# A change to a kernel

A Trainium2 kernel in raw Bass. Each change is traced through the code before it is run; then its result is given, and at the end why.

## The inputs

From the reference program:

~~~python
D_MODEL = 1024
BATCH = 1
SEQ = 512
DEPTH = 2
DEC_BATCH = 8
DEC_SEQ = 4
PAST_LEN = 4096
PAGE_SIZE = 128
N_A_LAYERS = DEPTH // 2
N_B_LAYERS = DEPTH - N_A_LAYERS
CONV_WIDTH = 31
D_FF = 4 * D_MODEL
N_HEADS = 8
QK_NOPE_DIM = 128
QK_ROPE_DIM = 64
V_HEAD_DIM = 128
Q_LORA = 768
KV_LORA = 256
ROPE_BASE = 10000.0
Q_BLOCK = 128
RMS_EPS = 1e-6
LN_EPS = 1e-5
ATTN_SCALE = (QK_NOPE_DIM + QK_ROPE_DIM) ** -0.5
kernel_name = 'yoco_conformer_conv_mla_decoder_step'
_drawn_inputs = setup_inputs
def setup_inputs(seed: int = 0) -> dict:
    key = jax.random.key(seed)
    ks = iter(jax.random.split(key, 40))
    f32 = jnp.float32
    n_pages = PAST_LEN // PAGE_SIZE
    n_used = DEC_BATCH * n_pages
    n_phys = (n_used * 5) // 4
    def nrm(shape, scale):
        return jax.random.normal(next(ks), shape, f32) * scale
    def gain(shape):
        return 1.0 + nrm(shape, 0.05)
    na, nbl = N_A_LAYERS, N_B_LAYERS
    d = D_MODEL
    page_table = jax.random.permutation(next(ks), n_phys)[:n_used].reshape(DEC_BATCH, n_pages).astype(jnp.int32)
    return {
        'x_prompt': nrm((BATCH, SEQ, d), 1.0),
        'x_sample': nrm((DEC_BATCH, DEC_SEQ, d), 1.0),
        'state_conv': nrm((na, DEC_BATCH, CONV_WIDTH - 1, d), 0.5),
        'cache_ckv': nrm((n_phys, PAGE_SIZE, KV_LORA), 1.0),
        'cache_kpe': nrm((n_phys, PAGE_SIZE, QK_ROPE_DIM), 1.0),
        'page_table': page_table,
        'g_mix': gain((DEPTH, d)),
        'g_ffn': gain((DEPTH, d)),
        'w_up': nrm((DEPTH, d, D_FF), d ** -0.5),
        'w_down': nrm((DEPTH, D_FF, d), 0.5 * D_FF ** -0.5),
        'w_pw1': nrm((na, d, 2 * d), d ** -0.5),
        'b_pw1': nrm((na, 2 * d), 0.02),
        'w_dw': nrm((na, CONV_WIDTH, d), CONV_WIDTH ** -0.5),
        'b_dw': nrm((na, d), 0.02),
        'g_cln': gain((na, d)),
        'b_cln': nrm((na, d), 0.02),
        'w_pw2': nrm((na, d, d), d ** -0.5),
        'b_pw2': nrm((na, d), 0.02),
        'g_kv_in': gain((d,)),
        'w_dkv': nrm((d, KV_LORA), d ** -0.5),
        'g_ckv': gain((KV_LORA,)),
        'w_kr': nrm((d, QK_ROPE_DIM), d ** -0.5),
        'w_uk': nrm((KV_LORA, N_HEADS, QK_NOPE_DIM), KV_LORA ** -0.5),
        'w_uv': nrm((KV_LORA, N_HEADS, V_HEAD_DIM), KV_LORA ** -0.5),
        'w_dq': nrm((nbl, d, Q_LORA), d ** -0.5),
        'g_q': gain((nbl, Q_LORA)),
        'w_uq': nrm((nbl, Q_LORA, N_HEADS * QK_NOPE_DIM), Q_LORA ** -0.5),
        'w_qr': nrm((nbl, Q_LORA, N_HEADS * QK_ROPE_DIM), Q_LORA ** -0.5),
        'w_o': nrm((nbl, N_HEADS * V_HEAD_DIM, d), (N_HEADS * V_HEAD_DIM) ** -0.5),
        'g_final': gain((d,)),
    }
def setup_inputs(seed=0):
    import zlib
    import numpy as np
    out = dict(_drawn_inputs(seed))
    spreads = {}
    factors = {'cache_ckv': 2.77,
     'cache_kpe': 5.254,
     'b_pw1': 2.716,
     'b_cln': 4.382,
     'b_pw2': 2.711,
     'g_q': 8.0}
    for name, (base, spread) in spreads.items():
        noise = np.random.default_rng([zlib.crc32(name.encode()), seed]).standard_normal(out[name].shape)
        drawn = base * np.exp(spread * noise) if base else spread * noise
        out[name] = __import__('jax').numpy.asarray(drawn.astype(out[name].dtype))
    for name, factor in factors.items():
        out[name] = (out[name] * factor).astype(out[name].dtype)
    return out
~~~

## The kernel

This version passes the check below. Parts that the changes do not touch are left out, as marked.

~~~python
from contextlib import ExitStack
import concourse.bass as bass
import numpy as np
from concourse import mybir
F32 = mybir.dt.float32
F32R = mybir.dt.float32r
I32 = mybir.dt.int32
ALU = mybir.AluOpType
ACT = mybir.ActivationFunctionType
AX = mybir.AxisListType
P = 128
D = 1024
DC = D // P
NP = 512
NB, NT = 8, 4
NS = NB * NT
T = NP + NS
HALF = T // 2
# ... lines 19 to 40 left out
NH = 8
ROPE = 64
QL, KL = 768, 256
QC, KC = QL // P, KL // P
PAST, PAGE = 4096, 128
PAGES = PAST // PAGE
RPC = 8
CK = P * RPC
# ... lines 49 to 56 stand in the diff
SK = CK // 2
NSC = NCH // 2
SPB = CPS // 2
TURNED = 2 * NH
# ... lines 61 to 66 stand in the diff
ROPE_BASE = 10000.0
VEC, at = {}, 0
for name, n in (("g_mix0", DC), ("g_ffn0", DC), ("g_kv", DC), ("g_mix1", DC), ("g_ffn1", DC), ("g_final", DC),
                ("b_pw1", 2 * DC), ("b_dw", DC), ("g_cln", DC), ("b_cln", DC), ("b_pw2", DC), ("g_ckv", KC),
                ("g_q", QC), ("w_dw", DC * TAPS)):
    VEC[name] = at
    at += n
NVEC = at
# ... lines 75 to 80 left out
    def __init__(self, eng, sem, lag=0, n=0):
        self.eng, self.sem, self.n = eng, sem, n - lag
# ... lines 83 to 86 left out
class Unit:
    def __init__(self, kind, n, nk, block=None, col=0, c=0, m=P, k0=0):
        self.kind, self.n, self.nk, self.block, self.col, self.c, self.m, self.k0 = kind, n, nk, block, col, c, m, k0
def plan():
    units, blocks = [], []
    def block(name, n, k, cols, dmas=1):
        blocks.append(dict(name=name, n=n, k=k, cols=cols, dmas=dmas, last=None))
        return len(blocks) - 1
    def pairs(kind, count, name=None, key=lambda c: c):
        for c in range(0, count, 2):
            b = block(name or kind, key(c), DC, 2 * P)
            units.extend([Unit(kind, c + j, DC, b, j * P) for j in range(2)])
    def mlp(layer):
        pairs("up", DC, f"up{layer}", lambda c: (0, c))
        for q in range(PAIRS):
            f, c = q // (DC // 2), q % (DC // 2) * 2
            g = layer * PAIRS + q
            b = block(f"up{layer}", (f + 1, c), DC, 2 * P)
            units.extend([Unit("part", g, KH, b, 0), Unit("sum", g, KH, c=1), Unit("part", g, KH, b, 0, k0=KH),
                          Unit("part", g, KH, b, P, k0=KH)] + [Unit("sum", g, KH, c=c) for c in (0, 3, 2)])
            b = block(f"down{layer}", (f, c), DC, 2 * P)
            units.extend([Unit("half", g, KH, b, j * P, k0=k0) for j in range(2) for k0 in (0, KH)])
        pairs("down", DC, f"down{layer}", lambda c: (FB - 1, c))
    for c in range(DC):
        b = block("pw1", c, DC, 2 * P)
# ... lines 112 to 115 left out
    units.append(Unit("kr", 0, DC, block("kr", 0, DC, P, 2), 0))
# ... lines 117 to 119 left out
    for n in range(NH // 2):
        units.append(Unit("qr", n, QC, block("qr", n, QC, P), 0))
        b = block("uq", 2 * n, QC, 2 * P)
# ... lines 123 to 131 left out
    for u, x in enumerate(units):
        if x.block is not None:
            blocks[x.block]["last"] = u
        wide = 1 if x.kind in ("part", "sum", "half", "uk", "uv") else 2
        place += place % wide
        x.place = place % 4
        x.after = None if held[x.place] is None else max(held[x.place:x.place + wide] + [units[u - 1].after or 0])
# ... lines 139 to 142 left out
        if x.kind not in ("part", "sum") and not (x.kind == "half" and x.k0 == 0):
# ... lines 144 to 150 left out
def decoder_program(nc, xT, hist, vecs, diags, cons, rope_tab, rows0, page_rows, page_table, cache_ckv, cache_kT, k_pages, x_keep, w_pw1, w_pw2, w_up, w_down,
                    w_dkv, w_kr, w_dq, w_uq, w_qr, w_uk, w_ukT, w_uv, w_o,
                    o_y, o_convp, o_convs, o_ckv, o_kpe):
    units, blocks = plan()
# ... lines 155 to 159 left out
    U_WO = at_u["wo", 0, 0]
    ML = [U_PW2 + DC, U_WO + DC]
    MB = [units[m].block for m in ML]
    LU = [m + DC for m in ML]
    QB = units[at_u["qr", 0, 0]].block
# ... lines 165 to 168 left out
    with ExitStack() as ctx:
        def sb(name, shape, dt=F32, to=ctx):
            return to.enter_context(nc.sbuf_tensor(name, shape, dt))
        def sem(name):
            return ctx.enter_context(nc.semaphore(name))
        turn_mem = ExitStack()
        rq = sb("rq", [P, NH // 4, 2, NP], F32R, turn_mem)
        ss = sb("ss", [P, SK], F32, turn_mem)
# ... lines 177 to 182 stand in the diff
        shift_mem.close()
        mh, ml = sb("mh", [P, DC, T], F32R), sb("ml", [P, DC, T], F32R)
        raw = sb("raw", [P, 2, DC * 2 * P])
        wh, wl = sb("wh", [P, 2, D], F32R), sb("wl", [P, 2, D], F32R)
        nat3_mem = ExitStack()
        nat3 = sb("nat3", [P, RPC * KL], F32, nat3_mem)
        nat3_mem.close()
        t0, t1 = sb("t0", [P, T]), sb("t1", [P, T])
        sq = sb("sq", [P, 2, T])
        onew_mem = ExitStack()
        onew = sb("onew", [P, 2, KL], F32, onew_mem)
        onew_mem.close()
# ... lines 195 to 197 left out
        qs = sb("qs", [P, KC + 2, NB, NS])
        eps = sb("eps", [P, 3])
        v_new = sb("v_new", [NS, KL])
        k_new = sb("k_new", [P, 3, NS])
        rows = sb("rows", [P, NB, CPS], I32)
        r0 = sb("r0", [P, CPS], I32)
        pages = sb("pages", [NB, PAGES], I32)
        tap_mem = ExitStack()
# ... lines 206 to 208 left out
        tap_mem.close()
        wuv = sb("wuv", [P, KC, NH, P])
        ps = ctx.enter_context(nc.psum_tensor("ps", [P, 8, 512], F32))
        first_half = ExitStack()
        xh = sb("xh", [P, DC, T], F32R, first_half)
        state_mem = ExitStack()
        sc, ss_ = sb("sc", [P, DC, HIST], F32, state_mem), sb("ss_", [P, DC, NB, HIST], F32, state_mem)
        state_mem.close()
        xl = sb("xl", [P, DC, T], F32R, first_half)
        mlp_mem = ExitStack()
        th, tl = sb("th", [P, KH, 4, HALF], F32R, mlp_mem), sb("tl", [P, KH, 4, HALF], F32R, mlp_mem)
        prep_mem = ExitStack()
        tt, bb = sb("tt", [P, 2, 4, HALF], F32, prep_mem), sb("bb", [P, 2, 2, T], F32, prep_mem)
        prep_mem.close()
        mh2, ml2 = sb("mh2", [P, DC, T], F32R, mlp_mem), sb("ml2", [P, DC, T], F32R, mlp_mem)
        ef = sb("ef", [P, HALF], F32, mlp_mem)
        mlp_mem.close()
        conv_mem = ExitStack()
# ... lines 227 to 233 left out
        conv_mem.close()
        att_mem = ExitStack()
        wukT, wuk = sb("wukT", [P, NH, KL], F32, att_mem), sb("wuk", [P, KC, NH, P], F32, att_mem)
# ... lines 237 to 240 left out
        vv = sb("vv", [P, 2, 2, 4, 2 * P], F32R, att_mem)
        pr = sb("pr", [P, 10 * P], F32, att_mem)
        stat = sb("stat", [P, 3, 4], F32, att_mem)
        kv_mem = ExitStack()
        kv, rk = sb("kv", [P, 3, T], F32, kv_mem), sb("rk", [P, T], F32, kv_mem)
        kv_mem.close()
        pth, ptl = sb("pth", [P, 10 * P], F32R, att_mem), sb("ptl", [P, 10 * P], F32R, att_mem)
        att_mem.close()
        first_half.close()
        smp_mem = ExitStack()
        nat0 = sb("nat0", [P, RPC * KL], F32, smp_mem)
        os_ = sb("os_", [P, KC, NH, NS], F32, smp_mem)
        sb("xh_rest", [P, DC * T - RPC * KL - KC * NH * NS], F32, smp_mem)
        nat1 = sb("nat1", [P, RPC * KL], F32, smp_mem)
        small_mem = ExitStack()
# ... lines 256 to 260 left out
        e_g = sb("e_g", [NS, SETS + 1, SPB, 2], F32, small_mem)
        e_m, e_d = sb("e_m", [NS, 3], F32, small_mem), sb("e_d", [NS, SETS + 1, SPB], F32, small_mem)
        e_w, e_t = sb("e_w", [NS, SETS + 1, SPB], F32, small_mem), sb("e_t", [NS, SETS + 1, SPB], F32, small_mem)
        small_mem.close()
        sb("xl_rest", [P, DC * T - RPC * KL], F32, smp_mem)
        nat2, nat4 = sb("nat2", [P, RPC * KL], F32, smp_mem), sb("nat4", [P, RPC * KL], F32, smp_mem)
        kp = sb("kp", [P, 2, RPC * ROPE], F32, smp_mem)
        sb("rope_rest", [P, 2 * T - 2 * RPC * ROPE], F32, smp_mem)
# ... lines 269 to 274 stand in the diff
        yo = sb("yo", [P, DC, T], F32, last_mem)
        last_mem.close()
        s_vec, s_con, s_hist, s_idx, s_att = (sem(n) for n in ("s_vec", "s_con", "s_hist", "s_idx", "s_att"))
        s_x = [sem(f"s_x{i}") for i in range(4)]
        w_in = [sem("w_in0"), sem("w_in1")]
        w_first, s_wdw = sem("w_first"), sem("s_wdw")
        w_hi, w_lo = sem("w_hi"), sem("w_lo")
        mm, freed = sem("mm"), sem("freed")
# ... lines 283 to 298 left out
        state_out = sem("state_out")
        rot, cos_out, rq_out = sem("rot"), sem("cos_out"), sem("rq_out")
        kcopy = sem("kcopy")
        vn_mm, k_hi, v_hi = sem("vn_mm"), sem("k_hi"), sem("v_hi")
        sc_mm, sc_max, pr_exp, pr_out = sem("sc_mm"), sem("sc_max"), sem("pr_exp"), sem("pr_out")
        pt_mm, pt_hi, pt_lo = sem("pt_mm"), sem("pt_hi"), sem("pt_lo")
        pv_mm, pv_hi, pv_lo = sem("pv_mm"), sem("pv_hi"), sem("pv_lo")
        qa_mm = sem("qa_mm")
# ... lines 307 to 312 stand in the diff
        s_pages = sem("s_pages")
        kt_mm, kt_act, kt_dve = sem("kt_mm"), sem("kt_act"), sem("kt_dve")
        ks_mm, ks_max, ks_exp = sem("ks_mm"), sem("ks_max"), sem("ks_exp")
        kp_mm, kp_out = sem("kp_mm"), sem("kp_out")
        ko_mm, ko_out = sem("ko_mm"), sem("ko_out")
        n_mm, n_max, n_exp, n_pt, n_out = (sem(n) for n in ("n_mm", "n_max", "n_exp", "n_pt", "n_out"))
        zeros = sem("zeros")
        e_in, e_diff, e_exp, e_fold, e_sum, e_mm, e_out = (
# ... lines 321 to 329 left out
        dve_low = (U_PW2 + 2, U_WO + 2, LD[1] + DC - 1)
# ... lines 331 to 333 left out
        PARTS = (slice(0, 2 * P), slice(2 * P, T))
        PART_BLOCKS = ((0, 1), (2, 3, 4))
        PART_ROOTS = (slice(0, 2), slice(2, 5))
# ... lines 337 to 339 left out
        SQUARES = sum(NORMS) - 2
        def last_out(i, h):
            return ps[:, bank_of(LD[1] + DC - 2 + i) + h, 0:PARTS[h].stop - PARTS[h].start]
        def last_square(i, h):
            return sq[:, (SQUARES + i) % 2, PARTS[h]]
        def mask_prompt(i):
            return con[:, CON["mask"] + 384 - P * i:CON["mask"] + 512]
        def latents(j):
            return (nat0, nat1, nat2, nat3, nat4, nat5, nat6)[NAT_SLOT[j]][:, :]
        def rotaries(j):
            m = KEY_SLOT[j]
# ... lines 351 to 357 stand in the diff
            same = [k for k in range(j) if slots[k] == slots[j]]
            return same[-1] if same else None
        def fills(slots, j):
            return sum(slots[k] == slots[j] for k in range(j + 1))
        def rotary_stack(n):
            return (xh[:, QC + n, 0:NP], xl[:, QC + n, 0:NP]) if n < 2 else (rq[:, n - 2, 0, :], rq[:, n - 2, 1, :])
        mask_new = con[:, CON["maskn"]:CON["maskn"] + 2 * NS].rearrange("p (a b) -> p a b", a=2)
        def halves(ap):
# ... lines 366 to 372 left out
        TA, TB = slice(0, HALF), slice(HALF, T)
# ... lines 374 to 380 left out
        def f32(ap):
            return ap.bitcast(F32)
# ... lines 383 to 391 left out
        blocks5 = [slice(j * P, (j + 1) * P) for j in range(4)] + [slice(T - P, T)]
# ... lines 393 to 396 left out
        def folded_at(b):
            return ps[:, 3, KL:KL + KC * NS] if b < NH // SPB - 1 else ps[:, 5, 0:KC * NS]
        def scores_at(i, par):
            return ps[:, 2 + par, (1 - par) * KL:(1 - par) * KL + SK // 2] if i < NH else ps[:, 3 + par, 0:SK // 2]
        def all_scores(i):
            flat = ps[:, :, :].rearrange("p a b -> p (a b)")
            return flat[:, 2 * 512 + KL:2 * 512 + KL + SK].rearrange("p (a b) -> p a b", a=2) if i < NH else ps[:, 3:5, 0:SK // 2]
        def probs_at(i):
            return ps[:, 2 if i < NH - 1 else 5, :]
        def values_at(i):
            return ps[:, 3, KL:2 * KL] if i < NH - 1 else ps[:, 6, 0:KL]
# ... lines 408 to 410 left out
        TGROUPS = [slice(0, 4 * P), slice(4 * P, 7 * P), slice(7 * P, 10 * P)]
# ... lines 412 to 418 left out
        def weight_raw(u):
# ... lines 420 to 424 left out
            if un.kind == "sum":
                return wsum[:, un.c, :, :]
            b = blocks[un.block]
            if b["name"] == "pw1":
                return raw[:, un.block % 2, :].rearrange("p (j c m) -> p j c m", j=2, c=DC)[:, un.col // P, :, :]
            place = raw[:, un.block % 2, 0:b["k"] * b["cols"]].rearrange("p (c m) -> p c m", c=b["k"])
            return place[:, un.k0:un.k0 + un.nk, un.col:un.col + P]
        def pair_raw(layer, q):
            n = MB[layer] + DC // 2 + 2 * q
            place = raw[:, n % 2, :].rearrange("p (c m) -> p c m", c=DC)
            return (place[:, 0:KH, 0:P], place[:, KH:DC, 0:P], place[:, 0:KH, P:2 * P], place[:, KH:DC, P:2 * P])
        PROJ = [at_u["uq", h, 0] for h in range(NH)]
# ... lines 437 to 439 left out
        block = ctx.enter_context(nc.Block())
        @block.sync
        def _(sp):
            def place_of(n):
                b = blocks[n]
                return raw[:, n % 2, 0:b["k"] * b["cols"]].rearrange("p (c m) -> p c m", c=b["k"])
            def load(n):
                b, name, i = blocks[n], blocks[n]["name"], blocks[n]["n"]
                if n >= 2:
                    sp.wait_ge(w_lo, blocks[n - 2]["last"] + 1)
                    un = units[blocks[n - 2]["last"]]
                    if un.kind == "part":
                        sp.wait_ge(w_sum_dve, 2 * un.n + 2)
                        sp.wait_ge(w_sum_pool, 2 * un.n + 2)
                if name == "pw1":
                    sp.dma_start(raw[:, n % 2, :], w_pw1[i]).then_inc(w_in[n % 2], 16)
                    return
                if name == "kr":
                    parts = [(j * ROPE, w_kr) for j in range(2)]
                elif name[:2] == "up":
                    parts = [(0, w_up[int(name[2])][:, i[0] * D + i[1] * P:i[0] * D + (i[1] + 2) * P])]
                elif name[:4] == "down":
                    parts = [(0, w_down[int(name[4])][i[0] * D:(i[0] + 1) * D, i[1] * P:(i[1] + 2) * P])]
                elif name == "dkv":
                    parts = [(0, w_dkv)]
                else:
                    w = dict(pw2=w_pw2, dq=w_dq, uq=w_uq, qr=w_qr, wo=w_o)[name]
                    parts = [(0, w[:, i * P:i * P + b["cols"]])]
                for col, w in parts:
                    sp.dma_start(place_of(n)[:, :, col:col + w.shape[1]],
                                 w.rearrange("(c p) m -> p c m", p=P)).then_inc(w_in[n % 2], 16)
            def sequence_page(n):
# ... lines 472 to 478 stand in the diff
                last = before(KEY_SLOT, j)
                if last is None:
                    sp.wait_ge(pv_mm, NH)
                else:
                    sp.wait_ge(ks_mm, last // 2 + 1)
                sp.wait_ge(k_seq[j // CPS], 16 * PAGES)
                sp.dma_start(rotaries(j), k_pages[j, :, 0, :]).then_inc(k_late[KEY_SLOT[j]], 16)
            def shift(c):
# ... lines 487 to 495 left out
            def first_block(j):
                at = slice(units[j].col * DC, (units[j].col + P) * DC)
                sp.dma_start(raw[:, 0, at], w_pw1[0, :, at]).then_inc((w_first, w_in[0])[j], 16)
# ... lines 499 to 507 left out
            load(1)
# ... lines 509 to 513 left out
            load(2)
            load(3)
            shift(0)
            for n in range(4, MB[0] + FB * DC - 2):
                if n < DC + 3:
                    shift(n - 3)
                if n == units[U_PW2].block + 3:
# ... lines 521 to 523 left out
                load(n)
# ... lines 525 to 533 left out
            load(MB[0] + FB * DC - 2)
            sp.dma_start(wuv[:, :, :, :], w_uv.rearrange("(c p) h v -> p c h v", p=P)).then_inc(s_att, 16)
            sp.dma_start(wukT[:, :, :], w_ukT).then_inc(s_att, 16)
            load(MB[0] + FB * DC - 1)
            for n in range(MB[0] + FB * DC, units[U_WO].block):
                if blocks[n]["name"] == "qr" and blocks[n]["n"] == 0:
                    sp.wait_ge(freed, units[LD[0] + DC - 1].done)
                    sp.dma_start(x_keep, x[:, :, :]).then_inc(x_kept, 16)
                    sp.wait_ge(src, FB * DC + 3)
                    sp.dma_start(o_ckv, kv[:, 0:KC, :]).then_inc(s_out, 16)
                    sp.dma_start(o_kpe, kv[0:ROPE, KC, :]).then_inc(s_out, 16)
                load(n)
                if n < QB:
                    for i in range(LATE_PAGES):
                        sequence_page(EARLY_PAGES * (MB[0] + FB * DC - DC - 5) + LATE_PAGES * (n - MB[0] - FB * DC) + i)
            last_pages = list(range(EARLY_PAGES * (MB[0] + FB * DC - DC - 5) + LATE_PAGES * (QB - MB[0] - FB * DC), NB * PAGES))
            for i in range(NH):
                if i > 0:
# ... lines 552 to 564 stand in the diff
            sp.wait_ge(e_mm, NB)
            sp.wait_ge(ko_mm, 1 + NSC)
            sp.dma_start(x[:, 3:DC, :], x_keep[:, 3:DC, :]).then_inc(x_back[1], 16)
            for n in range(units[U_WO].block + 3, len(blocks)):
                load(n)
            for h in range(2):
                for c in range(DC):
                    sp.wait_ge(y_out, h * DC + c + 1)
                    sp.dma_start(o_y[:, c, PARTS[h]], yo[:, c, PARTS[h]]).then_inc(s_out, 16)
            sp.wait_ge(s_out, 64 + 32 * DC)
        @block.gpsimd
        def _(pool):
            pf = nc.gpsimd
            def low(u):
# ... lines 579 to 583 left out
                pf.tensor_tensor(weight(wl, u), weight_raw(u), f32(weight(wh, u)), ALU.subtract).then_inc(w_lo, 1)
            def third_sum(layer, q):
# ... lines 586 to 590 left out
                pf.tensor_tensor(wsum[:, S3, :, :], a11, a21, ALU.subtract).then_inc(w_sum_pool, 1)
            def fourth_sum(layer, q):
                pool.wait_ge(w_sum_dve, 2 * (layer * PAIRS + q) + 2)
                a11, a12, a21, a22 = pair_raw(layer, q)
                pf.tensor_tensor(wsum[:, S4, :, :], a12, wsum[:, S2, :, :], ALU.subtract).then_inc(w_sum_pool, 1)
# ... lines 596 to 615 left out
            pf.memset(qs[64:128, KC, :, :], 0.0).then_inc(zeros, 1)
            pool.wait_ge(zeros, 1)
            pf.memset(qs[0:64, KC + 1, :, :], 0.0).then_inc(zeros, 1)
            pool.wait_ge(zeros, 2)
            pool.wait_ge(s_idx, 32)
            pf.tensor_scalar(rows[:, :, :], rows[:, :, :], float(ROWS), None, ALU.mult).then_inc(pool_at, 1)
            pool.wait_ge(pool_at, 1)
            for b in range(NB):
                pf.tensor_tensor(rows[:, b, :], rows[:, b, :], r0[:, :], ALU.add).then_inc(pool_at, 1)
# ... lines 625 to 627 left out
            for n in range(DC - LATER - 1, DC - 1):
                pool.wait_ge(sq_out, DC + n + 1)
                pool.wait_ge(sq_used, DC + n)
                pf.tensor_tensor(acc2[:, :], acc2[:, :], sq[:, (DC + n) % 2, :], ALU.add).then_inc(sq_used, 1)
            low(2 * DC)
            low(2 * DC + 1)
            for c in range(ML_POOL):
                pool.wait_ge(hi, DC + c + 1)
                pf.tensor_tensor(ml[:, c, :], v[:, c, :], f32(mh[:, c, :]), ALU.subtract).then_inc(lo, 1)
# ... lines 637 to 639 left out
            ck = cache_ckv.rearrange("n (s r) l -> (n s) (r l)", r=RPC)
            def gather(j):
                last = before(NAT_SLOT, j)
                if last is not None:
                    pool.wait_ge(ko_mm, 1 + last // 2 + 1)
                at = rows[:, j // CPS, j % CPS:j % CPS + 1]
                pf.indirect_dma_start(latents(j), None, ck, bass.IndirectOffsetOnAxis(ap=at, axis=0)
                                      ).then_inc(c_in[NAT_SLOT[j]], 16)
            def rotary_keys(j):
                pool.wait_ge(k_seq[j // CPS], 16 * PAGES)
# ... lines 650 to 661 stand in the diff
            pool.wait_ge(pool_at, 1 + NB)
            pool.wait_ge(mm, PROJ[NH - 1] + 1)
            gather(0)
            gather(1)
            pool.wait_ge(qa_mm, 1)
            gather(2)
            pool.wait_ge(kcopy, 2 + 4 * NH // 2)
            gather(3)
            pf.memset(e_g[:, SETS, :, 0], -BIG).then_inc(zeros, 1)
            pool.wait_ge(zeros, 3)
            pf.memset(e_g[:, SETS, :, 1], 0.0).then_inc(zeros, 1)
            pool.wait_ge(zeros, 4)
            for h in range(1, NH):
                low(UK[h])
# ... lines 676 to 683 stand in the diff
                    pool.wait_ge(w_lo, UK[NH - 1] + 1)
                    gather(TURNED)
                if h > 1:
                    gather(2 * h)
                    gather(2 * h + 1)
            pool.wait_ge(ks_mm, NH)
            rotary_keys(TURNED)
            rotary_keys(TURNED + 1)
            gather(TURNED + 1)
            gather(TURNED + 2)
            pool.wait_ge(pv_mm, NH)
            for j in range(TURNED + 3, NCH):
                gather(j)
            low(U_WO)
            low(U_WO + 1)
            for u in range(U_WO + 2, ML[1]):
                low(u)
            mlp(1)
        @block.scalar
        def _(act):
# ... lines 704 to 710 left out
            def high(u):
                un = units[u]
                if un.kind == "sum":
# ... lines 714 to 717 left out
                elif un.block is None:
# ... lines 719 to 721 left out
                else:
                    act.wait_ge(w_in[un.block % 2], blocks[un.block]["landed"])
# ... lines 724 to 726 left out
            def ahead(u):
                for n in FOLLOW.get(u, ()):
                    if not u < U_WO <= n:
# ... lines 730 to 741 left out
            def rotate(u):
                for k in range(3 if u == QR[0] else 4):
                    to, of = slice(32 * k, 32 * k + 32), slice(32 * (k ^ 1), 32 * (k ^ 1) + 32)
# ... lines 745 to 882 left out
            root_of(KL, 0, rk[:, :])
# ... lines 884 to 888 left out
            for part in (slice(0, 64), slice(64, P)):
                at = slice(0, 2) if part.start == 0 else slice(2, 4)
# ... lines 891 to 898 left out
            def rotary_split(n):
                src_()
                if n >= 2:
                    act.wait_ge(x_kept, 16)
# ... lines 903 to 905 left out
            def rotary_samples(n):
# ... lines 907 to 909 left out
                for e in range(2):
                    for half in range(2):
                        af.activation(
                            qs[64 * half:64 * half + 64, KC + half, :, NT * (2 * n + e):NT * (2 * n + e + 1)],
                            t0[64 * e:64 * e + 64, NP:T].rearrange("p (b t) -> p b t", t=NT),
                            ACT.Copy).then_inc(kcopy, 1)
            def project(h):
                act.wait_ge(mm, PROJ[h] + 1)
                split_hi(halves(mh[:, h, :]), acc_of(PROJ[h]))
# ... lines 919 to 921 left out
            def values_high(n, a):
# ... lines 923 to 925 left out
                af.activation(vv[:, n % 2, 0, 2 * a:2 * a + 2, :].rearrange("p a b -> p (a b)"),
                              ps[:, bank_of(u), :], ACT.Copy).then_inc(v_hi, 1)
            max_, pt_, pv_ = Seq(act, sc_max), Seq(act, pt_mm), Seq(act, pv_mm)
            def queries_s():
                act.wait_ge(qa_mm, 1)
                for c in range(KC):
                    af.activation(qs[:, c, :, :].rearrange("p b (h t) -> p h b t", t=NT),
                                  ps[:, 3, c * NH * NS:(c + 1) * NH * NS].rearrange("p (h b t) -> p h b t", h=NH, t=NT), ACT.Copy).then_inc(kcopy, 1)
            def keys(i, groups):
# ... lines 935 to 941 stand in the diff
                for i in (3, 2, 1, 0):
                    max_()
                    p = pr[:, POFF[i]:POFF[i] + P * (i + 1)]
                    af.activation(p, p, ACT.Exp, bias=stat[:, 0, i:i + 1], scale=-1.0,
                                  accum_out=stat[:, 1, i:i + 1]).then_inc(pr_exp, 1)
            ahead(U_DQ + QC - 1)
            keys_high(0)
            act.wait_ge(freed, units[U_DQ + QC - 1].done)
# ... lines 950 to 955 left out
            af.activation(v_new[:, :], ps[0:NS, 5, 0:KL], ACT.Copy).then_inc(kcopy, 1)
# ... lines 957 to 960 left out
            ahead(PROJ[0])
            rotary_samples(0)
            project(1)
            ahead(PROJ[1])
            for n in range(1, NH // 2):
# ... lines 966 to 968 left out
                ahead(PROJ[2 * n])
                rotary_samples(n)
                project(2 * n + 1)
                ahead(PROJ[2 * n + 1])
# ... lines 973 to 1024 left out
            for i in range(NH, NSC):
# ... lines 1026 to 1033 left out
                if i == NSC - 3:
                    high(U_WO)
                    high(U_WO + 1)
# ... lines 1037 to 1039 left out
            for c in range(DC):
                new_x(U_WO + c, xh2, "g_ffn1")
# ... lines 1042 to 1067 left out
        @block.vector
        def _(dve):
# ... lines 1070 to 1382 left out
            for part, at in ((slice(64, P), 0), (slice(0, 64), 3)):
# ... lines 1384 to 1443 left out
            def project(h):
                u = PROJ[h]
# ... lines 1446 to 1450 left out
                khi_()
                df.tensor_tensor(knl[:, :], ps[:, bank_of(UK[h]), :], f32(knh[:, :]), ALU.subtract).then_inc(freed, 1)
            def values_low(n, a):
                vhi_()
                high, low_ = (vv[:, n % 2, k, 2 * a:2 * a + 2, :].rearrange("p a b -> p (a b)") for k in range(2))
                df.tensor_tensor(low_, ps[:, bank_of(UV[n][a]), :], f32(high), ALU.subtract).then_inc(freed, 1)
            sc_, exp_, pth_, pvh_ = Seq(dve, sc_mm), Seq(dve, pr_exp), Seq(dve, pt_hi), Seq(dve, pv_hi)
            def keys(i, groups):
# ... lines 1459 to 1465 stand in the diff
                return pr[:, POFF[i]:POFF[i] + P * (i + 1)]
            def softmax():
                for i in (3, 2, 1, 0):
                    sc_()
                    df.tensor_tensor_reduce(out=prob(i), in0=ps[:, SBANK[i], 0:P * (i + 1)], in1=mask_prompt(i), scale=NSC_Q[:, i:i + 1], scalar=BIG,
                                            op0=ALU.add, op1=ALU.min, accum_out=stat[:, 0, i:i + 1]).then_inc(sc_max, 1)
            def normed():
                exp_(4)
# ... lines 1474 to 1502 left out
            def spread_weights(b):
                for s in range(SETS):
                    df.tensor_scalar(wd[NS * s:NS * (s + 1), 0:SPB], e_w[:, s, :], e_m[:, 2:3], None, ALU.mult).then_inc(e_fold, 1)
                g = slice(NS * (b % SETS), NS * (b % SETS + 1))
                df.tensor_scalar(wd[g, SPB:SPB + 1], e_w[:, SETS, 0:1], e_m[:, 2:3], None, ALU.mult).then_inc(e_fold, 1)
            def weighted_sum(b):
                g = slice(NS * (b % SETS), NS * (b % SETS + 1))
# ... lines 1510 to 1528 left out
            def cached_max(i):
                dve.wait_ge(ks_mm, i + 1)
# ... lines 1531 to 1535 left out
            def new_max():
                dve.wait_ge(n_mm, 1)
                link(df.tensor_tensor(sn[:, :, :], ps[:, 3, KL:KL + 2 * NS].rearrange("p (a b) -> p a b", a=2), mask_new, ALU.min))
# ... lines 1539 to 1573 left out
            for i in range(NH, NSC):
# ... lines 1575 to 1586 left out
            values_out(NSC - 1)
# ... lines 1588 to 1590 left out
            for c in range(DC):
                if c in (0, 3):
                    dve.wait_ge(x_back[c // 3], 16)
                new_x(U_WO + c, xl2, xh2, "g_ffn1")
# ... lines 1595 to 1625 left out
        @block.tensor
        def _(pe):
# ... lines 1628 to 1634 left out
            def product(u, ah, al, fresh=False, cols=None, norm_at=None, early_at=None, low_at=None):
# ... lines 1636 to 1638 left out
                cols = cols or [(h, slice(h * HALF, (h + 1) * HALF), HALF) for h in range(2)]
                for k in range(nk):
# ... lines 1641 to 1650 left out
                    for n, (w, a) in enumerate(((hw, ah), (hw, al), (lw, ah))):
                        for bank, part, width in cols:
# ... lines 1653 to 1655 left out
            def sums():
                nsum[0] += 1
                pe.wait_ge(sq_used, sum(NORMS[:nsum[0]]))
# ... lines 1659 to 1662 left out
            def query_sums():
                nsum[0] += 1
                pe.wait_ge(sq_used, sum(NORMS[:nsum[0]]))
# ... lines 1666 to 1729 left out
            def spread(to, a):
                for j in range(5):
                    at = slice(0, P) if j < 4 else slice(P - NS, P)
# ... lines 1733 to 1818 left out
            whole = [(0, slice(0, NP), NP)]
            def keys_product(h):
                product(UK[h], kh, kl, cols=whole)
# ... lines 1822 to 1831 left out
            def scores(h):
# ... lines 1833 to 1836 left out
                for i in (3, 2, 1, 0):
                    if i == 0 and h > 0:
                        pe.wait_ge(pv_lo, h)
                    q, n = slice(i * P, (i + 1) * P), P * (i + 1)
# ... lines 1841 to 1846 left out
                    tf.matmul(out, qr, kr[:, 2 - e, 0:n], start=False, stop=True).then_inc(sc_mm, 1)
# ... lines 1848 to 1857 left out
            def outputs(h):
                pe.wait_ge(freed, units[UV[h // 2][1]].done)
                for j in range(4):
                    if j < 3:
                        pe.wait_ge(pt_lo, 3 * h + j + 1)
                    at = slice(TOFF[j], TOFF[j] + TW[j])
                    out = ps[:, 7, j * P:NP]
                    vh, vl = (vv[:, (h // 2) % 2, k, j, (h % 2) * P:(h % 2 + 1) * P] for k in range(2))
# ... lines 1866 to 1869 left out
            def queries_s():
                pe.wait_ge(freed, units[PROJ[NH - 1]].done)
                for c in range(KC):
                    for h in reversed(range(NH)):
                        g = max(h - WIDE // NS + 1, 0)
                        m = tf.matmul(ps[:, 3, (c * NH + g) * NS:(c * NH + h + 1) * NS], wukT[:, h, c * P:(c + 1) * P],
                                      acc[:, g * NS:(h + 1) * NS], start=True, stop=True)
                m.then_inc(qa_mm, 1)
            def keys(i, groups):
# ... lines 1879 to 1889 stand in the diff
                        a = latents(j)[:, (2 * q + k // 2) * KL + (k % 2) * P:(2 * q + k // 2) * KL + (k % 2 + 1) * P]
                        m = tf.transpose(keys_at(n)[:, q * P:(q + 1) * P], a, ident)
                    m.then_inc(kt_mm, 1)
            lo_(7)
            keys_product(0)
            values_product(0, 0)
            lo_(2)
            product(QR[0], xh, xl, low_at=QC - 1)
# ... lines 1898 to 1901 left out
            product(PROJ[0], xh, xl)
            product(PROJ[1], xh, xl)
            for n in range(1, NH // 2):
                product(QR[n], xh, xl)
                product(PROJ[2 * n], xh, xl)
                product(PROJ[2 * n + 1], xh, xl)
# ... lines 1908 to 1911 left out
            def rotary_scores(i):
                b = i // SPB
                if i > 0:
                    pe.wait_ge(ks_exp, i)
                if 0 < i <= NH:
                    pe.wait_ge(kp_out, i)
                    pe.wait_ge(ko_out, i)
                if SPB < i <= NH and i % SPB == 0:
                    pe.wait_ge(e_out, (i - 1) // SPB)
                for s in range(SETS):
                    j = 2 * i + s // 2
                    if s % 2 == 0:
                        if j < TURNED + 2:
                            pe.wait_ge(k_in[KEY_SLOT[j]], 16 * fills(KEY_SLOT, j))
                        else:
                            pe.wait_ge(k_late[KEY_SLOT[j]], 16 * fills(KEY_SLOT[TURNED + 2:], j - TURNED - 2))
                    for par in range(2):
                        rows_ = slice(ROPE * par, ROPE * (par + 1))
# ... lines 1930 to 1950 stand in the diff
                            m = tf.matmul(scores_at(i, par)[NS * s:NS * (s + 1)].rearrange("p (q g s) -> p q g s", q=2, s=ROWS), qs[:, c, b, :],
                                          page_order(turned_latents(2 * i + s // 2, par, c), s), start=False, stop=(c == KC - 1))
                m.then_inc(ks_mm, 1)
            def scores_new():
                for n in range(2):
                    for c in range(3):
                        m = tf.matmul(ps[:, 3, KL + n * NS:KL + (n + 1) * NS], qs[:, c, SETS * n:SETS * (n + 1), :].rearrange("p a q -> p (a q)"),
                                      k_new[:, c, :], start=(c == 0), stop=(c == 2))
# ... lines 1959 to 1965 left out
            def values_new():
                pe.wait_ge(n_out, 1)
                for n in range(2):
                    m = tf.matmul(ps[:, 3, n * KL:(n + 1) * KL], pn[:, n, :], v_new[:, :], start=True, stop=True)
# ... lines 1970 to 1974 left out
                for c in range(KC):
                    m = tf.matmul(folded_at(b)[:, c * NS:(c + 1) * NS], oc[:, (SPB * b + 1) % SETS, c * P:(c + 1) * P], ident4[:, 0:NS], start=True, stop=True)
                m.then_inc(e_mm, 1)
            def probs_turned(i):
                pe.wait_ge(ks_exp, i + 1)
                for q in range(SETS):
                    m = tf.transpose(probs_at(i)[:, q * P:(q + 1) * P], ss[:, q * P:(q + 1) * P], ident)
                m.then_inc(kp_mm, 1)
# ... lines 1983 to 1990 stand in the diff
                        r = 2 * (2 * (s % 2) + q % 2) + q // 2
                        m = tf.matmul(values_at(i)[NS * s:NS * (s + 1)], pts[:, q, NS * s:NS * (s + 1)],
                                      latents(2 * i + s // 2)[:, r * KL:(r + 1) * KL], start=(q == 0), stop=(q == SETS - 1))
                m.then_inc(ko_mm, 1)
            def out_first(u, ks):
                if ks[0] == 0:
                    begin(u)
                hw, lw = weight(wh, u), weight(wl, u)
# ... lines 1999 to 2009 left out
            for h in range(NH):
# ... lines 2011 to 2014 left out
                turned_scores(h)
# ... lines 2016 to 2028 left out
                outputs(h)
                if h == 0:
                    values_new()
                if h > SPB and h % SPB == 1:
                    pe.wait_ge(ko_out, h + 1)
                    folded(h // SPB - 1)
                probs_turned(h)
            keys(NH, (2,))
# ... lines 2037 to 2045 stand in the diff
                    out_first(U_WO, range(3))
                if i % SPB == 1:
                    folded(i // SPB - 1)
                keys(i + 1, range(5, 7))
                if i % SPB == 1:
                    pe.wait_ge(e_out, i // SPB)
                probs_turned(i)
                keys(i + 1, (7,))
            out_first(U_WO, range(3, 6))
            values(NSC - 1)
            out_first(U_WO, range(6, DC))
            out_first(U_WO + 1, range(3))
            folded(NB - 1)
            out_first(U_WO + 1, range(3, 4))
            pe.wait_ge(e_out, NB)
            pe.wait_ge(kp_out, NSC)
# ... lines 2062 to 2067 left out
            out_first(U_WO + 1, range(4, DC))
            pe.wait_ge(s_lo, 1)
            for c in range(2):
                out_second(U_WO + c)
            for c in range(2, DC):
                product(U_WO + c, mh, ml)
# ... lines 2074 to 2089 left out
            def broadcast(h):
                pe.wait_ge(f_recip, h + 1)
                for i, j in enumerate(PART_BLOCKS[h]):
                    at = slice(0, P) if j < 4 else slice(P - NS, P)
# ... lines 2094 to 2111 left out
def kernel(x_prompt, x_sample, state_conv, cache_ckv, cache_kpe, page_table, g_mix, g_ffn, w_up, w_down,
# ... lines 2113 to 2133 left out
    rows0 = np.tile((np.arange(P) % ROWS)[:, None], (1, CPS))
    table = n(page_table)
    def turn(cache, c):
        keys = n(cache).reshape(-1, ROWS, RPC // 2, 2, c, n(cache).shape[-1] // c)
        keys = keys.transpose(0, 3, 5, 4, 2, 1) if c == 1 else keys.transpose(0, 5, 3, 4, 2, 1)
        return keys.reshape(keys.shape[0], P, -1, PAGE // 2)
# ... lines 2140 to 2146 left out
    ins = dict(
# ... lines 2148 to 2150 left out
        page_rows=np.repeat(table.reshape(NB, CPS, PPC).transpose(2, 0, 1), ROWS, 0), page_table=table,
# ... lines 2152 to 2160 left out
    at = 1 + list(ins).index("cache_kT")
    aps[at:at] = [nc.dram_tensor("k_pages", (NCH, P, PIECES, PPC * PAGE // 2), F32, kind="Internal").ap(),
# ... lines 2163 to 2167 left out
    ckv = r["o_ckv"].transpose(2, 1, 0).reshape(T, KL)
    kpe = r["o_kpe"].T
    return (y[:NP][None], y[NP:].reshape(NB, NT, D),
# ... lines 2171 to 2173 left out
            ckv[NP:].reshape(NB, NT, KL), kpe[NP:].reshape(NB, NT, ROPE))
~~~

## The check

Each version is built for the chip and then run in the instruction-level simulator with its race detector on. The run must end, and the outputs must be finite and agree with the reference within bounds. A version can fail by a data race, a semaphore race, a deadlock, NaN or inf, wrong values, a read of memory that it has not written, or a refusal by the build. The simulator fills memory that was never written with NaN and refuses most reads of bytes that still belong to an earlier tile.

## Change 1, to the kernel above

~~~diff
--- before.py
+++ after.py
@@ -49,8 +49,7 @@
 CPS = PAST // CK
 NCH = NB * CPS
 CB = 7
-ORDER = (0, 2, 4, 6, 1, 3, 5, 7)
-NG = len(ORDER)
+NG = 2 * 4
 ROWS = PAGE // RPC
 PPC = PAGES // CPS
 SETS = 4
@@ -61,6 +60,10 @@
 NAT_SLOT = [j % 4 if j < TURNED else (4, 0, 1, 5, 6, 2, 3)[(j - TURNED) % CB] for j in range(NCH)]
 KEY_SLOT = [j % 2 if j < TURNED + 2 else (2, 3, 4, 5, 6, 0, 1)[(j - TURNED - 2) % CB] for j in range(NCH)]
 PIECES = 1 + 2 * KC
+LOAD_AT = TURNED + 8
+LOADED = (28, 29, 30, 31)
+ORDERS = {i: [g for g in (0, 2, 4, 6, 1, 3, 5, 7) if 2 * i + g // 4 not in LOADED] for i in range(NH, NSC)}
+FIRST = {i: sum(len(ORDERS[k]) for k in range(NH, i)) for i in range(NH, NSC + 1)}
 SCALE = float((P + ROPE) ** -0.5)
 BIG, MASKED = 3.0e38, 1.0e35
 RMS_EPS, LN_EPS = 1e-6, 1e-5
@@ -177,6 +180,10 @@
         pts = sb("pts", [P, SETS, P], F32, turn_mem)
         oc = sb("oc", [P, SETS, KL], F32, turn_mem)
         turn_mem.close()
+        keys_mem = ExitStack()
+        keys_x = sb("keys_x", [P, RPC * KL], F32, keys_mem)
+        early_keys = sb("early_keys", [P, RPC * KL], F32, keys_mem)
+        keys_mem.close()
         x = sb("x", [P, DC, T])
         shift_mem = ExitStack()
         shifted = sb("shifted", [P, SLOTS, GROUPS, SPAN], F32, shift_mem)
@@ -269,6 +276,7 @@
         kt = sb("kt", [P, NG, SK], F32, smp_mem)
         nat5, nat6 = sb("nat5", [P, RPC * KL], F32, smp_mem), sb("nat6", [P, RPC * KL], F32, smp_mem)
         kp2 = sb("kp2", [P, CB - 2, RPC * ROPE], F32, smp_mem)
+        keys_pr = sb("keys_pr", [P, RPC * KL], F32, smp_mem)
         smp_mem.close()
         last_mem = ExitStack()
         xh2, xl2 = sb("xh2", [P, DC, T], F32R, last_mem), sb("xl2", [P, DC, T], F32R, last_mem)
@@ -307,6 +315,7 @@
         c_in = [sem(f"c_in{i}") for i in range(CB)]
         k_in = [sem(f"k_in{i}") for i in range(CB)]
         k_late = [sem(f"k_late{i}") for i in range(CB)]
+        t_late = {j: sem(f"t_late{j}") for j in LOADED}
         t_keys = [sem(f"t_keys{i}") for i in range(2)]
         x_kept, x_back = sem("x_kept"), [sem("x_back0"), sem("x_back1")]
         k_seq = [sem(f"k_seq{b}") for b in range(NB)]
@@ -351,7 +360,15 @@
             return kp[:, m, :] if m < 2 else kp2[:, m - 2, :]
         def turned_latents(j, par, c):
             n = (2 * par + c) * PPC * PAGE // 2
-            return f32(raw[:, j % 2, n:n + PPC * PAGE // 2])
+            return turned_buffer(j)[:, n:n + PPC * PAGE // 2]
+        def turned_buffer(j):
+            if j < 2:
+                return (early_keys[:, :], f32(vv[:, 1, :, :, :].rearrange("p a b c -> p (a b c)")))[j]
+            if j < NCH - 4:
+                return f32(raw[:, j // 2 % 2 if j > TURNED else j % 2, :])
+            if j < NCH - 2:
+                return (keys_x, keys_pr)[j % 2][:, :]
+            return kt[:, 4 * (j % 2):4 * (j % 2) + 4, :].rearrange("p g c -> p (g c)")
         def page_order(keys_, s):
             return keys_.rearrange("p (g q s) -> p q g s", g=PPC, s=ROWS)[:, 2 * (s % 2):2 * (s % 2) + 2]
         def before(slots, j):
@@ -472,7 +489,7 @@
                 b, p = n // PAGES, n % PAGES
                 page = sp.value_load(pages[b:b + 1, p:p + 1], min_val=0, max_val=cache_kT.shape[0] - 1)
                 j, w = n // PPC, PAGE // 2
-                np_ = PIECES if j < TURNED else 1
+                np_ = PIECES if j < TURNED or j in LOADED else 1
                 sp.dma_start(k_pages[j, :, 0:np_, n % PPC * w:(n % PPC + 1) * w],
                              cache_kT[bass.ds(page, 1), :, 0:np_, :].rearrange("n p e c -> (n p) e c")).then_inc(k_seq[b], 16)
             def rotary_keys(j):
@@ -552,13 +569,27 @@
                     sp.wait_ge(ks_mm, i)
                 for n in last_pages[i::NH]:
                     sequence_page(n)
+            def turned_keys(j):
+                sp.wait_ge(k_seq[j // CPS], 16 * PAGES)
+                sp.dma_start(turned_buffer(j), k_pages[j, :, 1:PIECES, :].rearrange("p e c -> p (e c)")).then_inc(t_late[j], 16)
             for j in range(TURNED + 2, NCH):
-                if j == NCH - 4:
+                if j == LOAD_AT:
                     sp.wait_ge(ks_mm, NH)
-                    load(units[U_WO].block)
-                    load(units[U_WO].block + 1)
+                    for k in LOADED:
+                        if k < NCH - 4:
+                            turned_keys(k)
+                    turned_keys(NCH - 4)
+                    turned_keys(NCH - 3)
                 rotary_keys(j)
-            sp.wait_ge(sc_mm, 4 * NH)
+            for k in range(2):
+                for j in LOADED:
+                    if j < NCH - 4 and j // 2 % 2 == k:
+                        sp.wait_ge(ks_mm, j // 2 + 1)
+                load(units[U_WO].block + k)
+            sp.wait_ge(ks_mm, NSC - 2)
+            turned_keys(NCH - 2)
+            turned_keys(NCH - 1)
+            sp.wait_ge(ks_mm, NSC - 1)
             sp.dma_start(x[:, 0:3, :], x_keep[:, 0:3, :]).then_inc(x_back[0], 16)
             load(units[U_WO].block + 2)
             sp.wait_ge(e_sum, NB)
@@ -650,12 +681,18 @@
                 pf.dma_start(rotaries(j), k_pages[j, :, 0, :]).then_inc(k_in[KEY_SLOT[j]], 16)
             def turned_keys(j):
                 pool.wait_ge(k_seq[j // CPS], 16 * PAGES)
-                pf.dma_start(f32(raw[:, j % 2, :]), k_pages[j, :, 1:PIECES, :].rearrange("p e c -> p (e c)")).then_inc(t_keys[j % 2], 16)
+                pf.dma_start(turned_buffer(j), k_pages[j, :, 1:PIECES, :].rearrange("p e c -> p (e c)")).then_inc(t_keys[j % 2], 16)
             for u in range(LD[0] + DC, UK[1]):
                 low(u)
+                if u == PROJ[2]:
+                    pool.wait_ge(x_kept, 16)
+                    turned_keys(0)
+                    turned_keys(1)
             pool.wait_ge(w_lo, PROJ[NH - 1] + 1)
-            turned_keys(0)
-            turned_keys(1)
+            for k in range(2):
+                pool.wait_ge(t_keys[k], 16)
+            turned_keys(2)
+            turned_keys(3)
             pool.wait_ge(freed, units[QR[NH // 2 - 1]].done)
             rotary_keys(0)
             rotary_keys(1)
@@ -676,8 +713,9 @@
                 if (h + 1) // 2 < NH // 2:
                     low(UV[(h + 1) // 2][(h + 1) % 2])
                 pool.wait_ge(ks_mm, h)
-                turned_keys(2 * h)
-                turned_keys(2 * h + 1)
+                if h > 1:
+                    turned_keys(2 * h)
+                    turned_keys(2 * h + 1)
                 rotary_keys(2 * h)
                 rotary_keys(2 * h + 1)
                 if h == NH - 1:
@@ -935,7 +973,9 @@
                 if i >= NSC:
                     return
                 for g in groups:
-                    n = NG * (i - NH) + g
+                    if g >= len(ORDERS[i]):
+                        return
+                    n = FIRST[i] + g
                     act.wait_ge(kt_mm, n + 1)
                     af.activation(kt[:, g, :], keys_at(n), ACT.Copy).then_inc(kt_act, 1)
             def softmax():
@@ -1459,7 +1499,9 @@
                 if i >= NSC:
                     return
                 for g in groups:
-                    n = NG * (i - NH) + g
+                    if g >= len(ORDERS[i]):
+                        return
+                    n = FIRST[i] + g
                     dve.wait_ge(kt_mm, n + 1)
                     df.tensor_copy(kt[:, g, :], keys_at(n)).then_inc(kt_dve, 1)
             def prob(i):
@@ -1879,11 +1921,13 @@
                 if i >= NSC:
                     return
                 for o in groups:
-                    g = ORDER[o]
+                    if o >= len(ORDERS[i]):
+                        return
+                    g = ORDERS[i][o]
                     j, k = 2 * i + g // 4, g % 4
                     if k == 0:
                         pe.wait_ge(c_in[NAT_SLOT[j]], 16 * fills(NAT_SLOT, j))
-                    n = NG * (i - NH) + o
+                    n = FIRST[i] + o
                     if n >= 4:
                         pe.wait_ge((kt_act, kt_dve)[n % 2], (n - 4) // 2 + 1)
                     for q in range(4):
@@ -1930,21 +1974,31 @@
                         tf.matmul(scores_at(i, par)[NS * s:NS * (s + 1)].rearrange("p (q g s) -> p q g s", q=2, s=ROWS), qs[rows_, KC + par, b, :],
                                   page_order(rotaries(j)[rows_, :], s), start=True, stop=False)
             def latent_scores(i, c):
-                b = i // SPB
-                pe.wait_ge(kt_act, 4 * (i - NH) + (2, 4)[c])
-                pe.wait_ge(kt_dve, 4 * (i - NH) + (2, 4)[c])
+                b, last = i // SPB, (FIRST[i] + len(ORDERS[i]) * (c + 1) // KC) // 2
+                pe.wait_ge(kt_act, last)
+                pe.wait_ge(kt_dve, last)
+                if c == 0 and 2 * i + 1 in LOADED:
+                    pe.wait_ge(t_late[2 * i + 1], 16)
                 for par in range(2):
                     for s in range(SETS):
-                        cols = slice((s % 2) * SK // 2, (s % 2 + 1) * SK // 2)
-                        m = tf.matmul(scores_at(i, par)[NS * s:NS * (s + 1)], qs[:, c, b, :], kt[:, ORDER.index(4 * (s // 2) + 2 * par + c), cols],
-                                      start=False, stop=(c == KC - 1))
+                        j, g = 2 * i + s // 2, 4 * (s // 2) + 2 * par + c
+                        out, q = scores_at(i, par)[NS * s:NS * (s + 1)], qs[:, c, b, :]
+                        if j in LOADED:
+                            m = tf.matmul(out.rearrange("p (q g s) -> p q g s", q=2, s=ROWS), q, page_order(turned_latents(j, par, c), s),
+                                          start=False, stop=(c == KC - 1))
+                        else:
+                            cols = slice((s % 2) * SK // 2, (s % 2 + 1) * SK // 2)
+                            m = tf.matmul(out, q, kt[:, ORDERS[i].index(g), cols], start=False, stop=(c == KC - 1))
                 if c == KC - 1:
                     m.then_inc(ks_mm, 1)
             def turned_scores(i):
                 b = i // SPB
                 rotary_scores(i)
                 for k in range(2):
-                    pe.wait_ge(t_keys[k], 16 * (i + 1))
+                    if i < NH:
+                        pe.wait_ge(t_keys[k], 16 * (i + 1))
+                    else:
+                        pe.wait_ge(t_late[2 * i + k], 16)
                 for c in range(KC):
                     for par in range(2):
                         for s in range(SETS):
@@ -1983,8 +2037,8 @@
             def values(i):
                 pe.wait_ge(kp_out, i + 1)
                 pe.wait_ge(ko_out, i + 1)
-                if i < NH:
-                    for j in (2 * i, 2 * i + 1):
+                for j in (2 * i, 2 * i + 1):
+                    if j < TURNED or j in LOADED:
                         pe.wait_ge(c_in[NAT_SLOT[j]], 16 * fills(NAT_SLOT, j))
                 for q in range(SETS):
                     for s in range(SETS):
@@ -2037,9 +2091,12 @@
             pe.wait_ge(pv_lo, NH)
             keys(NH, range(3, 8))
             for i in range(NH, NSC):
-                rotary_scores(i)
-                for c in range(KC):
-                    latent_scores(i, c)
+                if len(ORDERS[i]) > 0:
+                    rotary_scores(i)
+                    for c in range(KC):
+                        latent_scores(i, c)
+                else:
+                    turned_scores(i)
                 values(i - 1)
                 keys(i + 1, range(5))
                 if i == NSC - 1:
~~~

### Trace

1. Hunks in order.
 - ORDER becomes the dict ORDERS, and NG = 8.
 - LOAD_AT = 24, LOADED = (28..31) and FIRST are new.
 - `keys_x` and `early_keys` are new tiles sharing bytes with `x` and the turn tiles. `keys_pr` is new at the end of smp_mem.
 - `t_late[28..31]` are new semaphores.
 - `turned_buffer(j)` replaces `raw[:, j % 2]`.
 - `sequence_page` copies all PIECES for LOADED chunks.
 - The sync tail has new loads, and `sc_mm` is no longer waited on.
 - gpsimd loads chunks 0 and 1 early, then 2 and 3, and skips h = 1.
 - `keys` on three engines uses ORDERS and FIRST.
 - `latent_scores`, `turned_scores`, `values` and the PE loop gain branches.

2. Constants. CPS = 4, NCH = 32, NSC = 16, TURNED = 16, PIECES = 5, SK = 512. ORDERS[8..13] have 8 entries each; ORDERS[14] and ORDERS[15] are empty. FIRST is 0, 8, ..., 40 for i = 8..13, then 48, 48, 48. Buffers:
 - j = 0: early_keys
 - j = 1: `vv[:, 1]` (2*4*256 = 2048 floats)
 - j = 2..15: raw[j % 2]
 - j = 28: keys_x
 - j = 29: keys_pr
 - j = 30, 31: kt[0:4], kt[4:8] (2048 floats each)

 Each load is 4*512 = 2048 floats per partition, so the shapes match.

3. Placement at the turn tiles. rq takes 2048 floats, ss 512, pts 512 and oc 1024: 4096 in all, under x's 4352. So keys_x lies on rq, and early_keys on ss, pts and oc exactly. There is no growth here.

4. Does early_keys overwrite a live x? gpsimd writes after `low(PROJ[2])` and `x_kept >= 16`. sync issues the x_keep copy before loading qr 0. `low` follows the high part of PROJ[2]. wh has two places, so that high part follows products on normalized queries, which need everything derived from x. The x readers are finished. The pool wait makes no cycle, since sync issues the copy before the blocks that `low(PROJ[2])` needs. `k_seq[0]` needs sequence 0's 32 pages. They are therefore issued earlier.

5. Are ss, pts and oc written before chunk 0 has been read? The score maximum waits `ks_mm >= i + 1`, and ss, pts and oc follow scores 0. turned_scores(0) has read early_keys when ks_mm reaches 1. Closed for the visible writers.

6. Is `vv[:, 1]` free until turned_scores(0)? Its first writers are `values_high(1, a)` and `values_low(1, a)`, after the products of UV[1]. Head 2 is its first user, and gpsimd's low for UV[1][0] comes at h = 1. The PE call of that product is in left-out lines around `turned_scores(h)`. If it follows turned_scores(0), in-order matmul completion closes the overwrite, as the Trainium skill (TensorE: Matmul & The Clock Gate) states. Printed lines show no earlier use. The earlier MLP and conv tiles at these bytes are finished by PROJ[2].

7. t_keys counts. Chunks 0 and 1 give 16 each; gpsimd waits 16 on both before issuing 2 and 3. PE at i = 0 waits 16 and at i = 1 waits 32. At h = 2 gpsimd waits ks_mm 2, which implies PE has passed 32, then loads 4 and 5 into raw. At h = 7 the eighth load gives 128, and i = 7 waits 128. No two DMAs are in flight on one t_keys semaphore. This matches the warning in the Trainium skill (DMA: Bandwidth & Descriptors) that two DMAs sharing a semaphore can fill a count early. Chunks 2 and 3 still wait `w_lo >= PROJ[NH-1] + 1` before using raw.

8. Sync tail.
 - j = 18..22 wait `pv_mm >= 8`. j = 24 waits ks_mm 8, then loads 28 and 29.
 - rq under keys_x: scores(7) precede outputs(7) on PE, so pv_mm 8 covers the dropped `sc_mm` wait.
 - keys_pr lies past kp2. Any bytes of vv, pr, stat, pth or ptl there are finished by pv_mm 8 too.
 - k_pages pieces 1..4 of 28..31 are written by the changed `np_`, and `k_seq[7] >= 512` orders the read.

9. kt reuse. After ks_mm 14, scores 13 are complete, the last natural reader. keys(14) and keys(15) return at once on PE, ACT and DVE, so no later kt write exists. Chunks 30 and 31 go in, and turned_scores(15) waits both t_late. x[:, 0:3] returns after ks_mm 15, when scores 14 have read keys_x. The x[:, 3:DC] copy touches keys_x's last 416 floats later still.

10. Counters. For i = 13: FIRST = 40, c = 0 waits (40+4)//2 = 22, c = 1 waits 24; 48 groups give 24 per engine. For i = 8: 2 and 4, the old values. Parity of n stays with g. The wait at 24 also covers every copy out of the key banks before `out_first(U_WO)`.

11. Does moving the U_WO load after rotary_keys(31) make a cycle? j = 31 uses slot 1, last held by 24, so it waits ks_mm 13. ACT's `high(U_WO)` is in iteration 13. Scores 12 need ks_exp 12 and copies from earlier iterations. Scores 14 need chunks sync has already issued. No cycle. The inner `j < NCH - 4` loops are empty. raw was last read by turned_scores(7), and sync has waited ks_mm 8.

12. Score order for 28..31. The natural column is (q % 2)*128 + row, row = g*16 + s. `page_order` with q = 2, g = 8, s = 16 writes the same column order, so `values` may keep its r formula. `values` now waits c_in for these chunks because no transpose does. scores_at selects banks 3 and 4 for i >= NH, and rotary_scores waits ks_exp first. Gathers into reused slots wait ko_mm.

13. Space. smp_mem grows by 8192 bytes. Floats from xh's base: 8704, nat2 and nat4 4096, kp with its rest 1088, kt 4096, nat5 and nat6 4096, kp2 2560, keys_pr 2048, ending at 26688. mlp_mem ends at 8704+8704+8704+272 = 26384, 1216 bytes lower. att_mem ends at 21836 plus the rest of lines 237 to 240, which hold the key tiles. Whether that already reaches 26688 is left out, as is the full total. The change adds at most 1216 bytes to the peak.

14. Forecast. No visible fault. The riskiest new access is the chunk 1 load into `vv[:, 1]`, closed by the UV[1] products coming after turned_scores(0) on PE; the next risk is the small possible growth of the SBUF peak. A pass is expected.

Verdict before the run: it passes the check (chance of passing: 75 in 100).

### Result

The version passed the check.

## Why change 1 passed

A near version failed with a data race:

~~~text
RaceCondition: Single-core race (core 0)
READ(k_pages) without proper synchronization with prior op WRITE(k_pages) that updates k_seq7 to 48, but this READ only waited on k_seq7 >= 32. Both are SDMA packets (numbered per (queue, engine) ring, over the whole run, in the order their producers registered them): prior is packets on HWDGE queue of SP (qSPDynamicHW) engines 0,1,2,3,4,5,6,7,8,9,10,11,12,13,14,15 (#433 on engine 0); current is packets on HWDGE queue of SP (qSPDynamicHW) engines 0,1,2,3,4,5,6,7,8,9,10,11,12,13,14,15 (#469 on engine 0): the two DMAs spray these bytes over their engines differently (or the simulator does not kn [cut]
[cut]
~~~

From that version to this one:

~~~diff
--- before.py
+++ after.py
@@ -62,5 +62,5 @@
 PIECES = 1 + 2 * KC
 LOAD_AT = TURNED + 8
-LOADED = (NCH - 4, NCH - 3, NCH - 2, NCH - 1)
+LOADED = (28, 29, 30, 31)
 ORDERS = {i: [g for g in (0, 2, 4, 6, 1, 3, 5, 7) if 2 * i + g // 4 not in LOADED] for i in range(NH, NSC)}
 FIRST = {i: sum(len(ORDERS[k]) for k in range(NH, i)) for i in range(NH, NSC + 1)}
@@ -571,4 +571,5 @@
                     sequence_page(n)
             def turned_keys(j):
+                sp.wait_ge(k_seq[j // CPS], 16 * PAGES)
                 sp.dma_start(turned_buffer(j), k_pages[j, :, 1:PIECES, :].rearrange("p e c -> p (e c)")).then_inc(t_late[j], 16)
             for j in range(TURNED + 2, NCH):
~~~

The likeliest break was the new sync-side `turned_keys`. It reads `k_pages[j, :, 1:PIECES, :]` for chunks 28 to 31, which `sequence_page` now writes through the changed `np_`. All four belong to sequence 7, since 28 // 4 = 31 // 4 = 7. Its 32 page copies each add 16 to `k_seq[7]`, so `sp.wait_ge(k_seq[j // CPS], 16 * PAGES)` waits for 512, when every copy has landed.

Writes and reads both go out on SP's queue. The rule, from the Trainium skill (DMA: Bandwidth & Descriptors), is that sharing a queue or engine does not order a DMA's read after an earlier DMA's write; a DMA that reads what another wrote must wait for its full semaphore count.

The near version lacked that wait. Its message names a write of `k_pages` taking `k_seq7` to 48 and a read ordered only to 32, both on `qSPDynamicHW`. The count 48 fits a third copy. The printed lines do not fix its page, since `last_pages[i::NH]` steps by eight pages. The reader is `turned_keys(28)` or `turned_keys(29)`, because the loads of 30 and 31 are issued after `rotary_keys(28)` has waited for all of sequence 7. `rotary_keys` does wait on `k_seq[j // CPS]`, but before `LOAD_AT` = 24 sync has run it only for j = 18 to 23, sequences 4 and 5. Nothing there covers sequence 7.

The trace in hindsight. The forecast was right. Step 8 decided it: "`k_seq[7] >= 512` orders the read" is the line whose absence failed the near run. Recounts of the buffers, `FIRST`, the waits 22 and 24, and the 1216 bytes agree.

Step 6 rested on the left-out call of the UV[1] product, and step 4 on left-out readers of `x`. Step 13's 21836 holds 1088 floats inferred from `rope_rest`; the printed att_mem tiles alone end at 20748. The pass settles the doubts over `vv[:, 1]` and `early_keys` for the simulator, and the build settles the one over SBUF space; no chip run is shown.

To carry over. When a change adds a DMA that reads a DRAM buffer filled by earlier DMAs, check that its issuing engine is ordered after all of them: the sure way is that it first waits for the full count of that very buffer's semaphore, or for something that another engine issues after such a wait. Sharing the writers' queue does not order the read.
